# A change to a kernel

A Trainium2 kernel in raw Bass. Each change is traced through the code before it is run; then its result is given, and at the end why.

## The inputs

From the reference program:

~~~python
D_MODEL = 2048
BATCH = 1
SEQ = 256
DEPTH = 1
GLA_HEADS = 4
GLA_DK = (D_MODEL // 2) // GLA_HEADS
GLA_DV = D_MODEL // GLA_HEADS
GLA_GATE_RANK = 16
GLA_GATE_NORMALIZER = 16.0
GLA_CHUNK = 64
MLA_HEADS = 16
MLA_Q_RANK = D_MODEL // 4
MLA_KV_RANK = 512
MLA_NOPE = 128
MLA_ROPE = 64
MLA_V = 128
ROPE_THETA = 10000.0
Q_BLOCK = 128
FFN_HIDDEN = ((8 * D_MODEL // 3 + 255) // 256) * 256
NORM_EPS = 1e-6
N_MOD = 6
IN_WIDTHS = (GLA_HEADS * GLA_DK, GLA_HEADS * GLA_DK, GLA_HEADS * GLA_DV, GLA_HEADS * GLA_DV,
             GLA_GATE_RANK, MLA_Q_RANK, MLA_KV_RANK, MLA_ROPE, D_MODEL, D_MODEL)
IN_TOTAL = sum(IN_WIDTHS)
DEPTH_2 = 2
MEM_LEN = 256
HEAD_DIM = 128
MIX_W = D_MODEL
MEM_HEADS = 4
MEM_W = MEM_HEADS * HEAD_DIM
POOL_W = MIX_W - MEM_W
POOL_WINDOWS = (2, 4, 8, 16)
POOL_GROUPS = len(POOL_WINDOWS)
POOL_GC = POOL_W // POOL_GROUPS
NSA_W = MIX_W - MEM_W
NSA_HEADS = NSA_W // HEAD_DIM
NSA_KV_HEADS = 4
NSA_GROUP = NSA_HEADS // NSA_KV_HEADS
CMP_LEN = 32
def setup_inputs(seed=0):
    out = dict(first_inputs(seed))
    for name, value in second_inputs(seed + 1).items():
        if name != "x":
            out[name + "_2"] = value
    return out
def setup_inputs(seed=0):
    import zlib
    import numpy as np
    out = dict(_drawn_inputs(seed))
    spreads = {}
    factors = {'norm_mix_g': 8.0,
     'gla_onorm_g': 8.0,
     'mla_q_norm_g': 8.0,
     'mla_kv_norm_g': 8.0,
     'norm_ffn_g': 8.0,
     'mem_norm_g_2': 8.0,
     'a_pool_scale_2': 2.737,
     'kv_norm_g_2': 8.0,
     'cmp_pe_2': 4.339}
    for name, (base, spread) in spreads.items():
        noise = np.random.default_rng([zlib.crc32(name.encode()), seed]).standard_normal(out[name].shape)
        drawn = base * np.exp(spread * noise) if base else spread * noise
        out[name] = __import__('jax').numpy.asarray(drawn.astype(out[name].dtype))
    for name, factor in factors.items():
        out[name] = (out[name] * factor).astype(out[name].dtype)
    return out
~~~

## The kernel

This version passes the check below. Parts that the changes do not touch are left out, as marked.

~~~python
import math
from contextlib import ExitStack
import numpy as np
import concourse.bass as bass
from concourse import mybir
F32 = mybir.dt.float32
F32R = mybir.dt.float32r
I32 = mybir.dt.int32
ALU = mybir.AluOpType
ACT = mybir.ActivationFunctionType
AX = mybir.AxisListType
P = 128
S = 256
TT = S // P
D = 2048
# ... lines 16 to 18 left out
EPS = 1e-6
# ... lines 20 to 95 left out
    def __init__(self, name, tiles, kp, kc=4, width=NT, split=True, mode="T", dmas=1, rider=0, late=False, across=False, flat=False):
        self.name, self.tiles, self.kp, self.kc, self.width = name, tiles, kp, kc, width
        self.split, self.mode, self.dmas, self.rider = split, mode, dmas, rider
# ... lines 99 to 103 left out
        self.body, self.turns = (b, tiles // b) if tiles % b == 0 and (b * kp) % 4 == 0 else (tiles, 1)
# ... lines 105 to 118 left out
        self.split, self.rider, self.turns, self.dmas, self.tiles, self.body = True, 0, 1, 1, 1, 1
# ... lines 120 to 172 left out
LAST_BY_HALVES = {"w_out": 1, "nsa_out": 2}
# ... lines 174 to 182 left out
CUT_IN, CUT_AFTER = {}, {}
# ... lines 184 to 200 left out
for _i, _g in enumerate(PRODUCTS):
    _g.r0, _g.p0, _g.s0, _g.t0, _g.a0, _g.d0 = len(LANDED), _p, _s, _t, _a, _d
    _g.at = []
    for _k in range(_g.count):
# ... lines 205 to 217 left out
        for _k, (_q, _, _) in enumerate(_g.pieces):
# ... lines 219 to 222 left out
        for _k in (_s + _g.kp, _s + _g.kp + 1):
# ... lines 224 to 230 left out
    _s += _g.tiles * _g.kp * _g.split
# ... lines 232 to 234 left out
    _g.p1, _g.t1 = _p, _t
    _next = PRODUCTS[_i + 1] if _i + 1 < len(PRODUCTS) else None
    _g.ahead = bool(_g.split and _next and _next.split and (_g.turns == 1 or _next.dmas == 1))
    _g.first_ahead = _i > 0 and PRODUCTS[_i - 1].ahead
# ... lines 239 to 247 stand in the diff
         Norm("nsa", DC, sums="shared"),
         Norm("final2", DC, split=False, sums="rows")]
N = {}
# ... lines 251 to 264 stand in the diff
_a = 0
for _n, _w in ROPES:
    ROPE0[_n] = _a
    _a += _w
N_VEC_DMA = sum((a + w - 1) // P - a // P + 1 for a, w in VECTORS.values())
class Steps:
    def __init__(self, eng, sem):
        self.eng, self.sem, self.n = eng, sem, 0
    def wait(self, ins):
        self.n += 1
        ins.then_inc(self.sem, 1)
        self.eng.wait_ge(self.sem, self.n)
def program(nc, A, out):
    with ExitStack() as ctx:
# ... lines 279 to 283 left out
        RAW, WHI, WLO, XB, HB, OB, BIG, SMALL = (k * KB for k in (0, 32, 48, 64, 80, 112, 144, 192))
# ... lines 285 to 300 left out
        mem_t = at("mem_t", BIG, [P, DC, S])
# ... lines 302 to 367 left out
        kc = at("kc", BIG, [P, NSA_G, S])
# ... lines 369 to 400 left out
        rstd = keep("rstd", [P, S])
        diag = at("diag", rstd_at, [P, TT, P])
# ... lines 403 to 407 left out
        row_sq = keep("row_sq", [P, 2, TT, 4])
        row_both = keep("row_both", [P, 2, 2 * TT])
        row_var, row_rs = row_both[:, 0, :], row_both[:, 1, :]
# ... lines 411 to 417 left out
        misc_ps = [ctx.enter_context(nc.psum_tensor(f"misc_ps{i}", [P, 1024], F32)) for i in range(2)]
        bank = [misc_ps[i // 2][:, (i % 2) * 512:(i % 2 + 1) * 512] for i in range(4)]
# ... lines 420 to 423 left out
        def vec(name, i=0, n=1):
            a, _ = VECTORS[name]
            return cols[:, a + i:a + i + n]
        ident, ones = cst("ident"), cst("ones")
# ... lines 428 to 432 left out
        SCRATCH, SOURCE, DEST, GAIN = {}, {}, {}, {}
        SHIFT = {"mix": mod[:, 0:DC], "ffn": mod[:, 3 * DC:4 * DC]}
        DIAG = {"mix": diag_mix}
        for name_, scr, src_, dst_, gain_ in (
                ("mem0", None, mem_t[:], H_OUT, vec("mem_norm_g_2", 0, DC)),
                ("mem1", None, mem_t[:], (mem_hi, mem_lo), vec("mem_norm_g_2", DC, DC)),
                ("mix", (None, ntmp_b), mem_t[:], H_OUT, gain_eff[:, :]),
                ("cq", o_scr, latent["cq"], (cq_hi, cq_lo), vec("mla_q_norm_g", 0, 4)),
                ("ckv", o_scr, latent["ckv"], (ckv_hi, ckv_lo), vec("mla_kv_norm_g", 0, 4)),
                ("ffn", (None, ntmp_ffn), x, H_OUT, gain_eff[:, :]),
                ("pool", o_scr, x_gained, H_OUT, vec("norm_g_2", 0, DC)),
                ("kv", o_scr, x, H_OUT, vec("kv_norm_g_2", 0, DC)),
# ... lines 445 to 452 stand in the diff
            if name == "nsa":
                return nsa_probs[k % 3]
            return (probs + [mla_probs_2 if name.startswith("mla") else probs_2])[k % 3]
# ... lines 456 to 476 left out
        turn_out = [sem(f"turn_out{i}") for i in range(2)]
        nm_sq, nm_acc, nm_var, nm_std = sem("nm_sq"), sem("nm_acc"), sem("nm_var"), sem("nm_std")
# ... lines 479 to 483 left out
        diag_ready, nm_turned = sem("diag_ready"), sem("nm_turned")
# ... lines 485 to 488 left out
        nm_t, nm_hi, nm_lo, nm_plain = sem("nm_t"), sem("nm_hi"), sem("nm_lo"), sem("nm_plain")
# ... lines 490 to 511 left out
        ffn_in, ffn_down = rows(A["ffn_w_in"][0]), rows(A["ffn_w_down"][0])
# ... lines 513 to 524 left out
            def src(i, tb, g, q):
                cs = slice(c0 + 4 * q, c0 + 4 * q + 4)
                if g.turns > 1:
                    return ffn_down[:, cs, bass.ds(i * (g.body * NT) + tb * NT, NT)]
                return ffn_down[:, cs, tb * NT:tb * NT + NT]
# ... lines 530 to 559 left out
        def turns(eng, g, peel=False):
# ... lines 561 to 566 left out
        def do_next(steps):
            for do in steps:
                if do:
                    do()
                return
# ... lines 572 to 641 left out
        def pair_unit(h, tt, nk, scores, v, apart=1, **rest):
# ... lines 643 to 790 left out
        def _(pool):
# ... lines 792 to 833 left out
            pool.wait_ge(piece_done, G["nsa_zm"].p1)
            pool.dma_start(final_row[:], A["final_g_2"].unsqueeze(0).broadcast_to([P, D])).then_inc(ld_final, 16)
        @block.tensor
# ... lines 837 to 843 stand in the diff
                for i in turns(pe, g, peel):
                    for e_, (tb, q) in enumerate(g.order):
                        ps, tk = psum_tile(g, tb)
# ... lines 847 to 849 left out
                        if g.split:
                            s_ = g.s0 + e_
                            pe.wait_ge(cut_lo, s_ + 1 + per(i, g.body * g.kp))
                            slots = [w_hi[s_ % 2], w_lo[s_ % 2]]
                            passes = [(0, x_hi), (1, x_hi), (0, x_lo)]
                        else:
                            r = ring(g, tb, q)
                            pe.wait_ge(landed[r % 4], LANDED[r] + per(i, 16 * g.body * g.slots // 4))
                            slots, passes = [w_raw[r % 4]], [(0, x_hi)] + ([(0, x_lo)] if x_lo else [])
                        w = [t[:, 0:g.kc * g.width].rearrange("p (c n) -> p c n", c=g.kc) for t in slots]
                        by_halves = g.name in LAST_BY_HALVES and (tb, q) == g.order[-1]
                        if by_halves:
                            for k in range(q * g.kc, q * g.kc + g.kc):
                                for s_, v_ in chunk_ready(k) if tb == 0 and chunk_ready else ():
                                    pe.wait_ge(s_, v_)
                            for tt in range(TT):
                                for c in range(g.kc):
                                    for a, (wi, xx) in enumerate(passes):
                                        last = mm(ps[:, tt * 512:tt * 512 + g.width],
                                                  xx(tb, q * g.kc + c)[:, tt * P:(tt + 1) * P], w[wi][:, c, 0:g.width], False,
# ... lines 870 to 876 stand in the diff
                                for s_, v_ in chunk_ready(k):
                                    pe.wait_ge(s_, v_)
                            for b in range(2 if g.mode == "W" else 0):
                                wb = slice(b * P, (b + 1) * P)
                                mm(ps[:, b * NT:(b + 1) * NT], w[0][:, c, wb], h_both[:, :, k, :], begin, end)
                                last = mm(ps[:, b * NT:b * NT + S], w[1][:, c, wb], h_hi[:, k, :], False, end)
                            for a, (wi, xx) in enumerate(passes if g.mode != "W" else ()):
                                first, final = begin and a == 0, end and a == len(passes) - 1
                                xk = xx(tb, k)
# ... lines 886 to 905 left out
            def woven_products(name, guest_ready, guest_mm, between=()):
                g = G[name]
                for e_, (part, tb, q) in enumerate(g.pieces):
# ... lines 909 to 917 left out
                    hi, lo = (t[CUT_IN[s_]][:, 0:part.kc * part.width].rearrange("p (c n) -> p c n", c=part.kc) for t in (w_hi, w_lo))
                    for c in range(part.kc):
# ... lines 920 to 930 left out
                        for a, (w, x_) in enumerate(((hi, h_hi[:, k, :]), (lo, h_hi[:, k, :]), (hi, h_lo[:, k, :]))):
                            first, final = begin and a == 0, end and a == 2
# ... lines 933 to 959 left out
            def sum_pair(name, j):
                n = N[name]
                pe.wait_ge(nm_sq, n.a0 + j + 1)
                if j == 0 and n.k:
                    pe.wait_ge(nm_var, n.k)
                for e in range(2):
                    last = mm(bank[0][:, 0:S], ones, SCRATCH[name][0][:, j % 2, e * S:(e + 1) * S],
                              j == 0 and e == 0, j == n.n // 2 - 1 and e == 1)
                last.then_inc(nm_acc, 1)
            def norm(name):
                n = N[name]
                if n.sums == "pairs":
# ... lines 972 to 999 stand in the diff
                    k = ROPE0[name] + j
                    if j == 0 and after:
# ... lines 1002 to 1004 left out
                    mm(bank[1 + k % 2][:, 0:t.shape[-1]], rot, t, True, True).then_inc(rp_rot, 1)
                return [lambda j=j, t=t: one(j, t) for j, t in enumerate(chunks)]
            def attention_steps(name, values=None):
                us, u0, f0 = UNITS[name], U0[name], FIN0[name]
                n, fins = len(us), [f0]
                def unit_step(s_):
                    if s_ + 1 < n:
                        e_ = s_ + 1
# ... lines 1013 to 1219 left out
            woven, last = in_next_tile([lambda tb=tb: turn_merged(tb) for tb in range(BLK)], 1, 1)
# ... lines 1221 to 1226 left out
            def turn_residual(name, tb):
# ... lines 1228 to 1243 left out
                src = x_gained if name == "pool" else x
# ... lines 1245 to 1250 left out
            def turn_pair(part, j):
                t, n = G[f"ffn_in{part}"].t0 + 2 * j + 1, pairs_before(part) + j
# ... lines 1253 to 1255 left out
                for c in range(BLK):
                    for tt in range(TT):
                        last = nc.tensor.transpose(misc_ps[0][:, c * S + tt * P:c * S + tt * P + P],
                                                   o_tmp[:, 0, tt * NT + c * P:tt * NT + c * P + P], ident)
                last.then_inc(sw_turned, 1)
            def as_split(part):
# ... lines 1262 to 1268 stand in the diff
            product("pool_u", *h, chunk_ready=as_normed("pool"),
                    between=placed({0: lambda: turn_residual("pool", 3), 3: lambda: spread_roots("pool")}))
            product("pool_u_rest", *h)
# ... lines 1272 to 1276 left out
            def pool_mm(part, tb, k, c, begin, end):
                hi, lo = (t[3][:].rearrange("p (c n) -> p c n", c=3) for t in (w_hi, w_lo))
                for a, (w, x_) in enumerate(((hi, pool_hi), (lo, pool_hi), (hi, pool_lo))):
# ... lines 1280 to 1345 left out
        def _(act):
# ... lines 1347 to 1374 left out
            def cut_in_norm(name, chunk):
                for product_, (norm_, when) in CUT_IN_NORM.items():
                    for e, c in when.items():
                        if norm_ == name and c == chunk and not (e == 0 and G[product_].first_ahead):
                            cut_first(G[product_], e)
# ... lines 1380 to 1383 left out
            def product(name, take=None, between=(), hold=False, later=()):
                g, between = G[name], iter(between)
                if g.split and not g.precut:
                    cut_first(g, 0)
                for i in range(g.turns):
                    for tb in range(g.body):
                        if g.split:
                            first = g.done_at[tb - 1] + 1 if tb else 1
                            for e in range(first, g.done_at[tb] + 1):
                                done = i == 0 and e < g.precut
                                if not done and not (e == g.body * g.kp and i == g.turns - 1 and not g.ahead):
                                    cut(g, i, g.s0 + e, g.p0 + e, ring_of(g, e))
                                let_go(e - first)
                                do_next(between)
                        let_go()
                        if take:
                            held.append((0, lambda i=i, tb=tb: take_tile(g, take, i, tb)))
                        for k, do in enumerate(later):
                            held.append((k + 1, lambda i=i, tb=tb, do=do: do(i * g.body + tb, g)))
                if not hold:
                    let_go()
# ... lines 1405 to 1418 left out
            def copy_to(dst, func=ACT.Copy, scale=1.0, pre=()):
                def take(i, tb, g, ps, tk):
                    for s_, v_ in pre:
                        if tb == 0:
                            act.wait_ge(s_, v_)
                    d = dst(i, tb, g)
                    n = int(np.prod(d.shape[1:]))
                    src = ps[0:d.shape[0], 0:n]
                    if len(d.shape) == 3:
                        src = src.rearrange("p (a b) -> p a b", a=d.shape[1])
                    elif len(d.shape) == 4:
                        src = src.rearrange("p (a b c) -> p a b c", a=d.shape[1], b=d.shape[2])
                    f(d, src, func, scale=scale).then_inc(tk, 1)
                return take
            def chunks(t):
# ... lines 1434 to 1442 stand in the diff
                if j >= 2 or n.m0:
                    act.wait_ge(nm_acc, n.m0 + max(j - 1, 0))
                f(sq[:, j % 2, :].rearrange("p (a b) -> p a b", a=2), SOURCE[name](slice(2 * j, 2 * j + 2)),
                  ACT.Square).then_inc(nm_sq, 1)
            def sums(name):
                n = N[name]
                if n.sums == "shared":
                    return
                if n.sums == "pairs":
                    for j in range(n.n // 2):
                        square_pair(name, j)
                act.wait_ge(nm_var, n.k + 1)
                if n.sums == "rows":
                    w = 2 * TT if name == "pool" else TT
                    f(row_rs[:, 0:w], row_var[:, 0:w], ACT.Sqrt).then_inc(nm_std, 1)
# ... lines 1458 to 1475 stand in the diff
            def square_rows(name, src, kind, t, tiles=range(TT)):
                for tt in tiles:
                    k = N[name].a0 + (2 * TT * t + TT * kind if name == "pool" else TT * t) + tt
                    if k:
# ... lines 1480 to 1485 stand in the diff
                f(row_rs[:, tt:tt + 1], row_var[:, tt:tt + 1], ACT.Sqrt).then_inc(nm_std, 1)
                act.wait_ge(diag_ready, n.diag0 + tt + 1)
                act.wait_ge(row_gained, 8 + tt)
                f(out_rows[:, tt, D // 2:D], out_rows[:, tt, D // 2:D], ACT.Copy, scale=row_rs[:, tt:tt + 1]).then_inc(out_ready[1], 1)
            def squares(name):
                def of_x(tb, g):
                    t = g.t0 + tb
                    if g.name in LAST_BY_HALVES and tb == g.tiles - 1:
                        act.wait_ge(half_added, LAST_BY_HALVES[g.name])
# ... lines 1495 to 1500 stand in the diff
                            act.wait_ge(taken[t % 2], t // 2 + 1)
                        square_rows(name, x, 0, tb, [1])
                        return
                    if name in ("ffn", "pool"):
                        act.wait_ge(row_added, {"ffn": 0, "pool": 8}[name] + tb + 1)
# ... lines 1506 to 1657 left out
            def head_high(hd):
                act.wait_ge(gl_turned, hd + 1)
                for c in range(BLK):
                    f(o_hi[:, BLK * hd + c, :], misc_ps[0][:, c * S:(c + 1) * S], ACT.Copy,
                      scale=vec("gla_onorm_g", c)).then_inc(gl_high, 1)
            woven, last = in_next_tile([lambda hd=hd: head_high(hd) for hd in range(GLA_H)], 1, 1)
# ... lines 1664 to 1680 left out
            def latent_high(name):
                act.wait_ge(lat_turned, 1 + (name == "ckv"))
                hi = DEST[name][0]
# ... lines 1684 to 1698 left out
            def merged_high(tb):
                act.wait_ge(wo_turned, tb + 1)
                f(h_hi[:, BLK * tb:BLK * tb + BLK, :], misc_ps[0][:].rearrange("p (a b) -> p a b", a=BLK),
                  ACT.Copy).then_inc(wo_high, 1)
# ... lines 1703 to 1709 stand in the diff
                        return
                    n = pairs_before(part) + tb // 2
                    if n:
# ... lines 1713 to 1715 left out
            def residual_high(name, tb):
# ... lines 1717 to 1719 left out
                for c in range(BLK):
                    k = BLK * tb + c
                    f(h_hi[:, k, :], misc_ps[(tb + 1) % 2 if name == "nsa" else 0][:, c * S:(c + 1) * S], ACT.Copy, scale=GAIN[name][:, k:k + 1]).then_inc(nm_hi, 1)
# ... lines 1723 to 1817 left out
        def _(dve):
            v = nc.vector
            own = Steps(dve, dve_step)
            def f32(t):
                return t.bitcast(F32)
# ... lines 1823 to 1830 left out
            def cut_in_norm(name, chunk):
                for product_, (norm_, when) in CUT_IN_NORM.items():
                    for e, c in when.items():
                        if norm_ == name and c == chunk and not (e == 0 and G[product_].first_ahead):
                            cut_first(G[product_], e)
# ... lines 1836 to 1839 left out
            def product(name, take=None, between=(), hold=False):
                g, between = G[name], iter(between)
                if g.split and not g.precut:
                    cut_first(g, 0)
                for i in range(g.turns):
                    for tb in range(g.body):
                        if g.split:
                            first = g.done_at[tb - 1] + 1 if tb else 1
                            for e in range(first, g.done_at[tb] + 1):
                                q = e - tb * g.kp
                                done = i == 0 and e < g.precut
                                for s, n in AFTER[name][e - 1] if name in AFTER and e > CUT_EARLY.get(name, 0) else ():
                                    strip_piece(s, n)
                                if has_ada(g, tb, q - 1):
                                    ada_piece(g, i, tb, q - 1)
                                if not done and not (e == g.body * g.kp and i == g.turns - 1 and not g.ahead):
                                    cut(g, i, g.s0 + e, g.p0 + e, ring_of(g, e))
                                if e == first:
                                    let_go()
                                do_next(between)
                        let_go()
                        if take:
                            held.append(lambda i=i, tb=tb: take(i, tb, g, *psum_tile(g, tb)))
                if not hold:
                    let_go()
# ... lines 1865 to 1882 left out
            def ada_piece(g, i, tb, q):
# ... lines 1884 to 1892 left out
                for c in range(4):
# ... lines 1894 to 1896 left out
                    else:
# ... lines 1898 to 1901 left out
                        ins = v.scalar_tensor_tensor(acc, w[:, c, :], c_act[:, k:k + 1], acc, ALU.mult, ALU.add)
# ... lines 1903 to 1906 left out
            def strip_piece(s, n):
# ... lines 1908 to 1913 left out
                for c in range(nc_):
# ... lines 1915 to 1917 left out
                    else:
                        dve.wait_ge(strip_step, ops + c)
                        ins = v.scalar_tensor_tensor(acc, w[:, c, :], c_act[:, k:k + 1], acc, ALU.mult, ALU.add)
# ... lines 1921 to 1929 left out
            def strip_mod(s):
                dve.wait_ge(strip_sum, s + 1)
                src = bank[(3, 2, 3)[s]]
                c0, c1 = STRIPS[s][0] // P, sum(STRIPS[s]) // P
                two = lambda t: t.rearrange("p (a b) -> p a b", a=2)[:, :, c0:c1]
                v.tensor_tensor(two(mod[:, 0:2 * DC]), two(src[:, 0:2 * DC]), two(vec("ada_b", 0, 2 * DC)), ALU.add).then_inc(mod_ready, 1)
                mod_takes[0] += 1
                dve.wait_ge(mod_ready, mod_takes[0])
                v.scalar_tensor_tensor(gain_eff[:, c0:c1], mod[:, DC + c0:DC + c1], 1.0, vec("norm_mix_g", c0, c1 - c0),
                                       ALU.add, ALU.mult).then_inc(gain_ready, 1)
            def gain(name, part, c0=0, c1=DC):
                own.wait(v.scalar_tensor_tensor(gain_eff[:, c0:c1], mod[:, part * DC + c0:part * DC + c1], 1.0,
                                                vec(name, c0, c1 - c0), ALU.add, ALU.mult))
            def in_chunks(t, n=BLK):
# ... lines 1944 to 1952 stand in the diff
                    dve.wait_ge(nm_std, n.k)
                width = P * (n.n // GLA_H if n.sums == "heads" else n.n)
                v.tensor_scalar(var_, src, 1.0 / width, EPS, ALU.mult, ALU.add).then_inc(nm_var, 1)
                dve.wait_ge(nm_std, n.k + 1)
                own.wait(v.reciprocal(rs, rs))
            def row_roots(n):
                dve.wait_ge(nm_sq, n.a0 + (16 if n.name == "pool" else 8))
                if n.k:
                    dve.wait_ge(nm_std, n.k)
                both_sums = n.name == "pool"
                w = TT * (1 + both_sums)
                m = row_var[:, TT * both_sums:TT * both_sums + TT]
                own.wait(v.tensor_reduce(row_var[:, 0:w].rearrange("p (a b) -> p a b", b=TT),
                                         row_sq[:, 0:1 + both_sums], AX.X, ALU.add))
                if both_sums:
                    first = row_var[:, 0:TT]
                    own.wait(v.tensor_scalar(first, first, 1.0 / D, EPS, ALU.mult, ALU.add))
                    own.wait(v.tensor_scalar(m, m, 1.0 / D, None, ALU.mult))
                    v.scalar_tensor_tensor(m, first, EPS, m, ALU.mult, ALU.add).then_inc(nm_var, 1)
                else:
                    v.tensor_scalar(m, m, 1.0 / D, EPS, ALU.mult, ALU.add).then_inc(nm_var, 1)
                dve.wait_ge(nm_std, n.k + 1)
                ins = v.reciprocal(row_rs[:, 0:w], row_rs[:, 0:w])
                own.wait(ins)
                d = DIAG.get(n.name, diag)
                for tt in range(TT):
# ... lines 1979 to 2028 stand in the diff
                    dve.wait_ge(rp_rot, k + 1)
                    own.wait(v.tensor_tensor(var[:], bank[1 + k % 2][:, 0:S], rope_sin[:], ALU.mult))
                    own.wait(v.tensor_tensor(t, t, rope_cos[:], ALU.mult))
                    v.tensor_tensor(t, t, var[:], ALU.add).then_inc(rp_done, 1)
                    dve.wait_ge(rp_done, k + 1)
                return [lambda j=j, t=t: one(j, t) for j, t in enumerate(chunks)]
            def turn_heads(t, cos=None, sin=None):
                n = t.shape[1]
                cos, sin = ((tab if tab is not None else full[0:32, :].unsqueeze(1).broadcast_to([32, n, S]))
                            for tab, full in ((cos, rope_cos), (sin, rope_sin)))
                tmp = head_turned[:, 0:n * t.shape[2]].rearrange("p (a b) -> p a b", a=n)
                own.wait(v.stream_shuffle(tmp, t, [(k + 16) % 32 for k in range(32)]))
                own.wait(v.tensor_tensor(tmp, tmp, sin, ALU.mult))
# ... lines 2042 to 2061 left out
            def attention_steps(name):
                us, u0, fins = UNITS[name], U0[name], [FIN0[name]]
                n = len(us)
                def unit_step(s_):
                    if 0 <= s_ - 4 < n and us[s_ - 4]["last"]:
# ... lines 2067 to 2069 left out
                        hi, lo = o_hi[:, pair, u["q"]], o_lo[:, pair, u["q"]]
# ... lines 2071 to 2086 left out
                    if 0 <= s_ < n:
# ... lines 2088 to 2094 left out
                            ins = v.tensor_scalar(p, sc, u["scale"], None, ALU.mult)
                        else:
                            ins = v.scalar_tensor_tensor(p, sc, u["scale"], both(u["add"]), ALU.mult, ALU.add)
# ... lines 2098 to 2252 left out
            def head_low(hd):
                for c in range(BLK):
                    if c % 2 == 0:
                        dve.wait_ge(gl_high, BLK * hd + c + 2)
                    ins = v.scalar_tensor_tensor(o_lo[:, BLK * hd + c, :], misc_ps[0][:, c * S:(c + 1) * S],
# ... lines 2258 to 2315 left out
            woven, last = in_next_tile([lambda tb=tb: merged_low(tb) for tb in range(BLK)], 2, 1)
# ... lines 2317 to 2319 left out
            def residual(name, gated=False, gain=None):
                sums_, gains = {"w_out": 0, "ffn_down0": 4, "ffn_down1": 8}.get(name), {"ffn_down1": 0, "nsa_out": 4}.get(name)
                def halves_of_last(tb, g, ps, tk):
                    cs, n, t = slice(tb * NT, (tb + 1) * NT), LAST_BY_HALVES[name], g.t0 + tb
                    for tt in range(TT):
# ... lines 2325 to 2329 left out
                        if gated:
                            ins = v.tensor_tensor(gated_sum[:, tt, :], half, gate_row[:, cs], ALU.mult)
                            if tt == 0:
                                own.wait(ins)
# ... lines 2334 to 2339 stand in the diff
                            else:
                                ins.then_inc(row_added, 1)
                                dve.wait_ge(row_added, sums_ + tb + 1)
                        else:
                            ins = v.tensor_tensor(x[:, tt, cs], x[:, tt, cs], half, ALU.add)
# ... lines 2345 to 2363 left out
                def take(i, tb, g, ps, tk):
# ... lines 2365 to 2370 left out
                    rows = ps[:].rearrange("p (t n) -> p t n", t=TT)
# ... lines 2372 to 2384 left out
                    if gain is not None:
                        dst, k = gain
                        if k == 0:
                            dve.wait_ge(ld_part[tb % 2], 16 * (tb // 2) + 16)
                        elif tb == 0:
# ... lines 2390 to 2392 left out
                            t = g.t0 + tb
                            dve.wait_ge(taken[t % 2], t // 2 + 1)
                        v.tensor_tensor(dst[:, :, cs], x[:, :, cs], row.unsqueeze(1).broadcast_to([P, TT, NT]),
# ... lines 2396 to 2402 stand in the diff
                tile_is_done(dve, g, i, tb)
                last_taken(dve, g, i, tb)
                t = o_tmp[:, 0, :]
                v.tensor_tensor(t, ps[:], t, ALU.mult).then_inc(tk, 1)
            def residual_low(name, tb):
                n = N[name]
                for c in range(BLK):
                    k = BLK * tb + c
                    if c % 2 == 0:
                        dve.wait_ge(nm_hi, n.c0 + k + 2)
                    src = misc_ps[(tb + 1) % 2 if name == "nsa" else 0]
                    v.scalar_tensor_tensor(h_lo[:, k, :], src[:, c * S:(c + 1) * S], GAIN[name][:, k:k + 1],
                                           f32(h_hi[:, k, :]), ALU.mult, ALU.subtract).then_inc(nm_lo, 1)
# ... lines 2416 to 2422 left out
            def wide_sum(t, c0=0, norms=0):
                def take(i, tb, g, ps, tk):
# ... lines 2425 to 2429 left out
                    if norms:
                        own.wait(ins)
                        ins = v.tensor_tensor(d, d, rstd[:].unsqueeze(1).broadcast_to([P, 2, S]), ALU.mult)
# ... lines 2433 to 2441 left out
            for part in range(2):
                woven, last = in_next_pair([lambda j=j: pair_low(part, j) for j in range(FFN_PARTS[part])], 2)
# ... lines 2444 to 2463 left out
            def centre(g_):
# ... lines 2465 to 2469 left out
                ins = v.scalar_tensor_tensor(run_b[:, cs, :], s_[:, cs, :], 0.5 ** (g_ + 1), u_t[:, cs, :],
# ... lines 2471 to 2571 left out
~~~

## The check

Each version is built for the chip and then run in the instruction-level simulator with its race detector on. The run must end, and the outputs must be finite and agree with the reference within bounds. A version can fail by a data race, a semaphore race, a deadlock, NaN or inf, wrong values, a read of memory that it has not written, or a refusal by the build. The simulator fills memory that was never written with NaN and refuses most reads of bytes that still belong to an earlier tile.

## Change 1, to the kernel above

~~~diff
--- before.py
+++ after.py
@@ -239,9 +239,11 @@
     _g.precut = len(CUT_IN_NORM[_g.name][1]) if _g.name in CUT_IN_NORM else CUT_EARLY.get(_g.name, int(_g.first_ahead))
     G[_g.name] = _g
 ADA_TILES = _a
+HALVED = 4
 class Norm:
     def __init__(self, name, n, split=True, sums="pairs", turns=False, tmp=False):
         self.name, self.n, self.split, self.sums, self.turns, self.tmp = name, n, split, sums, turns, tmp
+        self.halved = HALVED if turns else 0
 NORMS = [Norm("mem0", DC, sums="rows"), Norm("mem1", DC, sums="shared"), Norm("mix", DC, sums="rows", tmp=True),
          Norm("gla", DC, split=False, sums="heads"), Norm("cq", QR // P, sums="latent"), Norm("ckv", KVR // P, sums="latent"),
          Norm("ffn", DC, sums="rows", turns=True, tmp=True), Norm("pool", DC, sums="rows"), Norm("kv", DC, sums="rows"),
@@ -251,14 +253,14 @@
 _a = _c = _k = _m = _pl = _tm = _tu = _di = 0
 for _g in NORMS:
     _g.k, _g.a0, _g.m0, _g.c0, _g.plain0, _g.tmp0, _g.turn0, _g.diag0 = _k, _a, _m, _c, _pl, _tm, _tu, _di
-    _k += _g.sums != "shared"
+    _k += (_g.sums != "shared") + (_g.halved > 0)
     _a += {"pairs": _g.n // 2, "rows": 16 if _g.name == "pool" else 8, "shared": 0, "heads": GLA_H * TT, "latent": TT}[_g.sums]
     _m += {"pairs": _g.n // 2, "rows": 0, "shared": 0, "heads": 0, "latent": 0}[_g.sums]
-    _c += _g.n * _g.split
+    _c += (_g.n + _g.halved) * _g.split
     _pl += _g.n * (not _g.split)
-    _tm += _g.n * _g.tmp
-    _tu += _g.n // 2 * _g.turns
-    _di += _g.sums == "rows"
+    _tm += (_g.n + _g.halved) * _g.tmp
+    _tu += (_g.halved * TT + (_g.n - _g.halved) // 2) * _g.turns
+    _di += (_g.sums == "rows") * (TT if _g.halved else 1)
     N[_g.name] = _g
 ROPES = [("mla_kr", 2), ("mla_q0", BLK), ("mla_q1", BLK)]
 ROPE0 = {}
@@ -445,8 +447,15 @@
                 ("nsa", o_scr, x, H_OUT, vec("norm_g_2", DC, DC))):
             SCRATCH[name_], DEST[name_], GAIN[name_] = scr, dst_, gain_
             SOURCE[name_] = src_ if N[name_].turns else (lambda c, t=src_: t[:, c, :])
+        def low_of(name, c):
+            n = N[name]
+            return n.c0 + (n.halved * (TT - 1) if c < n.halved else n.halved) + c + 1
         def turned_chunk(name, c):
             return bank[c // 2 % 3][:, c % 2 * S:c % 2 * S + S]
+        def norm_units(name):
+            n = N[name]
+            return ([(c, slice(tt * P, (tt + 1) * P)) for tt in range(TT) for c in range(n.halved)] +
+                    [(c, slice(0, S)) for c in range(n.halved, n.n)])
         gate_store = nc.dram_tensor("gate_store", (2, D), F32, kind="Internal").ap()
         mem_store = [nc.dram_tensor(f"mem_store{i}", (P, 2, 1024), F32, kind="Internal").ap() for i in range(2)]
         def probs_of(name, k):
@@ -837,7 +846,7 @@
         def _(pe):
             def mm(o, l, r, start, stop):
                 return nc.tensor.matmul(o, l, r, start=start, stop=stop, skip_group_check=True)
-            def product(name, x_hi, x_lo=None, ready=(), chunk_ready=None, between=(), peel=False):
+            def product(name, x_hi, x_lo=None, ready=(), chunk_ready=None, between=(), peel=False, first_halves=None):
                 g, between = G[name], iter(between)
                 for s_, v_ in ready:
                     pe.wait_ge(s_, v_)
@@ -870,7 +879,15 @@
                                                   c == g.kc - 1 and a == len(passes) - 1)
                                 if tt == 0:
                                     last.then_inc(half_done, 1)
-                        for c in range(0 if by_halves else g.kc):
+                        halved = first_halves is not None and e_ == 0
+                        for tt in range(TT if halved else 0):
+                            for c in range(g.kc):
+                                for s_, v_ in first_halves(tt, c):
+                                    pe.wait_ge(s_, v_)
+                                for a, (wi, xx) in enumerate(passes):
+                                    last = mm(ps[:, tt * 512:tt * 512 + g.width],
+                                              xx(tb, c)[:, tt * P:(tt + 1) * P], w[wi][:, c, 0:g.width], c == 0 and a == 0, False)
+                        for c in range(0 if by_halves or halved else g.kc):
                             k = q * g.kc + c
                             begin, end = k == 0, k == g.kp * g.kc - 1
                             if tb == 0 and chunk_ready and (not peel or isinstance(i, int)):
@@ -972,28 +989,37 @@
                     for j in range(n.n // 2):
                         sum_pair(name, j)
             def turn_rows(name, g):
-                n = N[name]
-                pe.wait_ge(diag_ready, n.diag0 + (n.sums == "rows"))
                 if g >= 3:
-                    pe.wait_ge(nm_lo, n.c0 + 2 * (g - 3) + 2)
+                    pe.wait_ge(nm_lo, low_of(name, 2 * (g - 3) + 1))
                 for j in range(2):
                     for tt in range(TT):
                         c = 2 * g + j
-                        out_, in_ = turned_chunk(name, c)[:, tt * P:(tt + 1) * P], SOURCE[name][:, tt, c * P:(c + 1) * P]
-                        if n.sums == "shared":
-                            last = nc.tensor.transpose(out_, in_, ident)
-                        else:
-                            last = mm(out_, in_, diag[:, tt, :], j == 0 and tt == 0, True)
+                        last = mm(turned_chunk(name, c)[:, tt * P:(tt + 1) * P], SOURCE[name][:, tt, c * P:(c + 1) * P],
+                                  diag[:, tt, :], j == 0 and tt == 0, True)
                 last.then_inc(nm_turned, 1)
+            def turn_half(name, tt):
+                n = N[name]
+                pe.wait_ge(diag_ready, n.diag0 + tt + 1)
+                for c in range(n.halved):
+                    mm(turned_chunk(name, c)[:, tt * P:(tt + 1) * P], SOURCE[name][:, tt, c * P:(c + 1) * P],
+                       diag[:, tt, :], c % 2 == 0 and tt == 0, True).then_inc(nm_turned, 1)
+            def half_ready(name):
+                def ready(tt, c):
+                    n = N[name]
+                    if (tt, c) == (0, n.halved // 2):
+                        turn_half(name, 1)
+                    if tt and c % 2:
+                        turn_rows(name, n.halved // 2 + c // 2)
+                    return [(nm_lo, n.c0 + tt * n.halved + c + 1)]
+                return ready
             def turned_norm(name):
-                for _ in range({"ffn": 5}.get(name, 0)):
+                for _ in range(2):
                     mm(bank[0], ident, const[:, 0:512], True, True)
-                for g in range(2):
-                    turn_rows(name, g)
+                turn_half(name, 0)
                 def chunk_ready(k):
                     if k % 2 and k // 2 + 2 < N[name].n // 2:
                         turn_rows(name, k // 2 + 2)
-                    return [(nm_lo, N[name].c0 + k + 1)]
+                    return [(nm_lo, low_of(name, k))]
                 return chunk_ready
             def rotations(name, rot, chunks, after=None):
                 def one(j, t):
@@ -1262,7 +1288,8 @@
                 return lambda k: [(sw_ready, pairs_before(part) + k // BLK + 1)] if k % BLK == 0 else []
             for part in range(2):
                 woven, last = in_next_pair([lambda j=j: turn_pair(part, j) for j in range(FFN_PARTS[part])], 1)
-                product(f"ffn_in{part}", *h, chunk_ready=None if part else turned_norm("ffn"), between=woven)
+                product(f"ffn_in{part}", *h, chunk_ready=None if part else turned_norm("ffn"), between=woven,
+                        first_halves=None if part else half_ready("ffn"))
                 if part:
                     last = placed({1: last[-1], **{5 * tb + 6: lambda tb=tb: turn_residual("pool", tb) for tb in range(3)}})
                 product(f"ffn_down{part}", of(sw_hi), of(sw_lo), chunk_ready=as_split(part), between=last, peel=True)
@@ -1434,9 +1461,6 @@
                 return lambda i, tb, g: t[:, bass.ds(per(i, g.body * BLK) + tb * BLK, BLK), :]
             def columns(t):
                 return lambda i, tb, g: t[:, :, bass.ds(per(i, g.body * NT) + tb * NT, NT)]
-            def norm(name):
-                sums(name)
-                apply(name)
             def square_pair(name, j):
                 n = N[name]
                 sq = SCRATCH[name][0]
@@ -1458,18 +1482,12 @@
                 else:
                     f(rstd[:], var[:], ACT.Sqrt).then_inc(nm_std, 1)
             def apply(name):
-                n = N[name]
+                n, hi = N[name], DEST[name][0]
                 cut_in_norm(name, -1)
-                if n.split:
-                    hi = DEST[name][0]
-                    for c in range(n.n):
-                        if name.startswith("mem"):
-                            if c % 4 == 0:
-                                act.wait_ge(turn_out[c // 4 % 2], c // 8 + 1)
-                            f(hi[:, c, :], mem_t[:, c, :], ACT.Copy, scale=GAIN[name][:, c:c + 1]).then_inc(nm_hi, 1)
-                        else:
-                            act.wait_ge(nm_t, n.tmp0 + c + 1)
-                            f(hi[:, c, :], SCRATCH[name][1][:, c % 2, :], ACT.Copy).then_inc(nm_hi, 1)
+                for j, (c, ts) in enumerate(norm_units(name)):
+                    act.wait_ge(nm_t, n.tmp0 + j + 1)
+                    f(hi[:, c, ts], SCRATCH[name][1][:, c % 2, ts], ACT.Copy).then_inc(nm_hi, 1)
+                    if ts.stop == S:
                         cut_in_norm(name, c)
             def root_table():
                 f(stats[:, 17:18], half_pi, ACT.Sqrt)
@@ -1480,6 +1498,9 @@
                         act.wait_ge(nm_sq, k)
                     f(sq_out[:], src[:, tt, t * NT:(t + 1) * NT], ACT.Square,
                       accum_out=row_sq[:, kind, tt, t:t + 1]).then_inc(nm_sq, 1)
+            def half_root(name, tt):
+                act.wait_ge(nm_var, N[name].k + tt + 1)
+                f(row_rs[:, tt:tt + 1], row_var[:, tt:tt + 1], ACT.Sqrt).then_inc(nm_std, 1)
             def scale_out(tt):
                 n = N["final2"]
                 act.wait_ge(nm_var, n.k + tt + 1)
@@ -1495,6 +1516,8 @@
                         square_rows(name, x, 0, tb, [0])
                         if name == "final2":
                             scale_out(0)
+                        else:
+                            half_root(name, 0)
                         if name == "ffn":
                             act.wait_ge(row_added, tb + 1)
                         else:
@@ -1703,7 +1726,8 @@
             woven, last = in_next_tile([lambda tb=tb: merged_high(tb) for tb in range(BLK)], 2, 1)
             product("mla_wo", between=drain + woven[3:])
             product("w_out", between=last, later=squares("ffn"))
-            norm("ffn")
+            half_root("ffn", 1)
+            apply("ffn")
             def silu_gate(part):
                 def take(i, tb, g, ps, tk):
                     if tb % 2:
@@ -1944,9 +1968,6 @@
                 return t.rearrange("p (a b) -> p a b", a=n)
             def some(t, i, tb, g, n=BLK):
                 return t[:, bass.ds(per(i, g.body * n) + tb * n, n), :]
-            def norm(name):
-                sums(name)
-                apply(name)
             def root_mean_square(n, rs, var_, src):
                 dve.wait_ge(nm_acc, n.m0 + {"pairs": n.n // 2}.get(n.sums, 1))
                 if n.k:
@@ -1979,50 +2000,46 @@
                     k = TT * both_sums + tt
                     ins = v.tensor_scalar(d[:, tt, :], ident, row_rs[:, k:k + 1], None, ALU.mult)
                 ins.then_inc(diag_ready, 1)
+            def half_variance(name, tt):
+                n, m = N[name], row_var[:, tt:tt + 1]
+                dve.wait_ge(nm_sq, n.a0 + 7 + tt)
+                if tt == 0:
+                    dve.wait_ge(nm_std, n.k)
+                own.wait(v.tensor_reduce(m, row_sq[:, 0, tt, :], AX.X, ALU.add))
+                v.tensor_scalar(m, m, 1.0 / D, EPS, ALU.mult, ALU.add).then_inc(nm_var, 1)
+            def half_diagonal(name, tt):
+                r = row_rs[:, tt:tt + 1]
+                dve.wait_ge(nm_std, N[name].k + tt + 1)
+                own.wait(v.reciprocal(r, r))
+                v.tensor_scalar(diag[:, tt, :], ident, r, None, ALU.mult).then_inc(diag_ready, 1)
             def sums(name):
                 n = N[name]
                 if n.sums == "rows":
                     row_roots(n)
                 elif n.sums != "shared":
                     root_mean_square(n, rstd[:], var[:], bank[0][:, 0:S])
-            def apply(name, between=(), before={}):
-                n, between = N[name], iter(between)
-                src, gain = SOURCE[name], GAIN[name]
+            def apply(name):
+                n, units, (hi, lo) = N[name], norm_units(name), DEST[name]
+                gain, shift, tmp = GAIN[name], SHIFT[name], SCRATCH[name][1]
+                half_diagonal(name, 0)
                 cut_in_norm(name, -1)
-                hi, lo = DEST[name]
-                shift = SHIFT.get(name)
-                if not n.tmp:
-                    for c in range(n.n):
-                        dve.wait_ge(nm_hi, n.c0 + c + 1)
-                        v.scalar_tensor_tensor(lo[:, c, :], src(c), gain[:, c:c + 1],
-                                               f32(hi[:, c, :]), ALU.mult, ALU.subtract).then_inc(nm_lo, 1)
-                        cut_in_norm(name, c)
-                    return
-                tmp = SCRATCH[name][1]
-                for c in range(n.n + 1):
-                    if c in before:
-                        before[c]()
-                    if c < n.n:
-                        if n.c0 + c:
-                            dve.wait_ge(nm_lo, n.c0 + max(c - 1, 0))
-                        if n.turns:
-                            dve.wait_ge(nm_turned, n.turn0 + c // 2 + 1)
-                        if shift is None and n.turns:
-                            ins = v.scalar_tensor_tensor(tmp[:, c % 2, :], turned_chunk(name, c), gain[:, c:c + 1], rstd[:],
-                                                         ALU.mult, ALU.mult)
-                        elif shift is None:
-                            ins = v.scalar_tensor_tensor(tmp[:, c % 2, :], src(c), gain[:, c:c + 1], rstd[:], ALU.mult, ALU.mult)
-                        else:
-                            ins = v.tensor_scalar(tmp[:, c % 2, :], turned_chunk(name, c) if n.turns else src(c),
-                                                  gain[:, c:c + 1], shift[:, c:c + 1], ALU.mult, ALU.add)
-                        ins.then_inc(nm_t, 1)
-                    if c:
-                        e = c - 1
-                        dve.wait_ge(nm_hi, n.c0 + e + 1)
-                        v.tensor_tensor(lo[:, e, :], tmp[:, e % 2, :], f32(hi[:, e, :]), ALU.subtract).then_inc(nm_lo, 1)
-                        cut_in_norm(name, e)
-                        if e % 2:
-                            do_next(between)
+                for j in range(len(units) + 1):
+                    if j < len(units):
+                        c, ts = units[j]
+                        dve.wait_ge(nm_lo, n.c0 + max(j - 1, 0))
+                        dve.wait_ge(nm_turned, n.turn0 + (j if j < TT * n.halved else TT * n.halved + (c - n.halved) // 2) + 1)
+                        v.tensor_scalar(tmp[:, c % 2, ts], turned_chunk(name, c)[:, ts], gain[:, c:c + 1], shift[:, c:c + 1],
+                                        ALU.mult, ALU.add).then_inc(nm_t, 1)
+                    if j:
+                        c, ts = units[j - 1]
+                        dve.wait_ge(nm_hi, n.c0 + j)
+                        v.tensor_tensor(lo[:, c, ts], tmp[:, c % 2, ts], f32(hi[:, c, ts]), ALU.subtract).then_inc(nm_lo, 1)
+                        if ts.stop == S:
+                            cut_in_norm(name, c)
+                    if j == 0:
+                        half_variance(name, 1)
+                    elif j == 1:
+                        half_diagonal(name, 1)
             def rotations(name, chunks):
                 def one(j, t):
                     k = ROPE0[name] + j
@@ -2334,6 +2351,7 @@
                             else:
                                 ins.then_inc(tk, 1)
                                 dve.wait_ge(taken[t % 2], t // 2 + 1)
+                                half_variance("ffn", 0)
                             ins = v.tensor_tensor(x[:, tt, cs], x[:, tt, cs], gated_sum[:, tt, :], ALU.add)
                             if tt == 0:
                                 ins.then_inc(half_added, 1)
@@ -2396,7 +2414,7 @@
                                         ALU.mult).then_inc(row_gained, 1)
                 return take
             product("w_out", residual("w_out", gated=True), between=last)
-            norm("ffn")
+            apply("ffn")
             def up(i, tb, g, ps, tk):
                 if tb % 2 == 0:
                     return
~~~

### Trace

1. Hunks in order.
 - Tables: `HALVED = 4`; `halved` is 4 for "ffn", the only printed norm with `turns=True`. The strides of `nm_std`/`nm_var`, `nm_lo`/`nm_hi`, `nm_t`, `nm_turned` and `diag_ready` change.
 - `low_of` and `norm_units`: counts and units for `h_hi`, `h_lo` and `tmp`.
 - PE `product`: a `first_halves` path over `ps[:, tt * 512:...]` for `e_ == 0`.
 - PE `turn_rows`, `turn_half`, `half_ready`, `turned_norm`: banks 0 to 2 of `misc_ps`, `diag`, `nm_turned`. Dummy matmuls go from five to two.
 - The call of `ffn_in0` gains `first_halves`.
 - ACT: `norm` removed, `apply` rewritten by units, `half_root` added and called from `squares`.
 - DVE: `norm` removed, `half_variance` and `half_diagonal` added, `apply` rewritten, `half_variance("ffn", 0)` placed inside `halves_of_last`.

2. Table counts. Units for "ffn" are 2*4 + 12 = 20, and `_c` and `_tm` grow by 16+4 = 20. Turns: PE increments 4+4 per half, then once for each g = 2..7, total 14; `_tu` grows by 4*2 + 12//2 = 14. Variances, roots and diagonals are two each, matching `_k` and `_di`. `low_of(c<4)` = c0+4+c+1, which is unit 4+c; `low_of(c>=4)` = c0+4+c+1, which is unit 8+(c-4). All agree.

3. Can the half sums deadlock? At the last w_out tile, DVE finishes the tt=0 add and increments `half_added`. ACT squares row half 0, the seventh square, so `nm_sq` reaches a0+7. DVE in its tt=1 turn runs `half_variance("ffn", 0)`, which waits exactly a0+7, and `nm_var` reaches k+1. ACT's `half_root(name, 0)` waits that and raises `nm_std` to k+1, then waits `row_added`, which DVE supplies afterwards. ACT then makes square a0+8. DVE's `apply` begins with `half_diagonal(name, 0)` on `nm_std` k+1. No cycle. The `else` branch in `squares` is reached only for names in `LAST_BY_HALVES` (w_out and nsa_out); "final2" takes the other branch, and the gated branch holding `half_variance` is the w_out one as printed.

4. Does the second half close? DVE j=0 waits `nm_turned` turn0+1, reads unit 0, then runs `half_variance(name, 1)` on a0+8. ACT's `half_root("ffn", 1)` stands before its `apply`, so `nm_std` k+2 needs only DVE's j=0. ACT then makes unit 0's high part, and DVE j=1 writes low 0 and runs `half_diagonal(name, 1)`, so `diag_ready` reaches diag0+2. PE needs that at `(tt, c) == (0, 2)`, after `nm_lo` c0+2. DVE reaches j=3 with turns 1..4, all from `turn_half(0)`; j=4 needs turn 5, from `turn_half(1)`, whose waits are already met. No cycle.

5. Later turns. `half_ready(1,1)` issues `turn_rows(2)` into bank 2 with no wait. `half_ready(1,3)` issues g=3 into bank 0, waiting `low_of(1)` = c0+6, hence after units 4 and 5. Then k=5 issues g=4 into bank 1 after `low_of(3)` = c0+8; k=11 issues g=7. `nm_turned` 9 to 14 come in the order that DVE waits for them. These pair turns keep a bank whole: one increment after both chunks and both halves.

6. `tmp` reuse. Unit 2 writes `tmp[:, 0, 0:128]` after `nm_lo` c0+1, so unit 0 is read out. Unit 8 writes `tmp[:, 0, :]` after c0+7, covering unit 6 and unit 2. Unit 9 waits c0+8, covering unit 7. `diag[:, 1, :]` is written while PE may read only `diag[:, 0, :]`. Closed.

7. Accumulation flags in the turned banks. In `turn_half(0)` the even chunk starts and clears the bank's bits; c=1 lands on clear bits in columns 256:384 and overwrites. `turn_half(1)` never starts and finds columns 128:256 and 384:512 still clear, so it overwrites. Bits behave per quadrant and column, as the Trainium skill's PSUM page states. Each product writes all 128 partitions, so values are right. In `product`, each tt starts at `c == 0 and a == 0` in its own bank at `tt * 512`. Closed, taking the left-out N path to use the same layout.

8. Who may touch bank 0 while `turn_half(0)` runs? Chunks 0 and 1 both map to `bank[c // 2 % 3]` = bank 0, at columns 0:256 and 256:512. PE now executes:
 - c=0: matmul to bank 0, columns 0:128, `.then_inc(nm_turned, 1)`
 - c=1: matmul to bank 0, columns 256:384, `.then_inc(nm_turned, 1)`

 DVE at j=0 waits `n.turn0 + (j ...) + 1` = turn0+1, then `v.tensor_scalar(... turned_chunk(name, c)[:, ts] ...)` reads bank 0, columns 0:128, all partitions. Its other wait, `nm_lo` at n.c0, was met by earlier norms. Is there an order between that read and PE's c=1 write? PE waits nothing between c=0 and c=1, and DVE waits only for c=0. They are unordered, one write and one read in the same bank and quadrants. The old `turn_rows` incremented once, after both chunks, and its next writer of a bank waited `nm_lo` for the bank's last chunk.

9. Are disjoint columns enough? The Trainium skill's PSUM page says a TensorE write and a VectorE read in one bank and quadrant collide even at different columns, with no arbitration, and asks that semaphores guard by bank × quadrant. The surrounding code keeps that rule: `residual_low` waits `n.c0 + k + 2` on even c, so DVE enters a bank only after ACT has finished both of its chunks.

10. The same gap elsewhere. At unit 2 (bank 1, turn0+3), PE may still be writing c=3 in bank 1. At `half_ready(0,2)` PE knows only `nm_lo` c0+2, while DVE's unit 3 read of bank 1, columns 256:384, is released by that same c0+2; PE's `turn_half(1)` writes c=2 at bank 1, columns 128:256, without waiting for it. At unit 4, DVE reads bank 0, columns 128:256, after turn0+5 while PE writes c=1 to 384:512 in bank 0. Four places share the fault.

11. Remaining places. The two dummies write bank 0 before any new wait, as the five did; `turn_half(0)` is held by `diag_ready`, which DVE raises after its own earlier reads. Any callers of the removed `norm` and of the trimmed `apply` for other norms would be in left-out lines, so nothing is drawn from them. New operands are legal: DVE reads one PSUM tensor per `tensor_scalar`, and ACT roots a [128,1] SBUF column.

12. Weighing. Counts, flags and waits close, and no deadlock is found. The one fault is bank ordering: `nm_turned` now counts single chunks, so DVE reads a bank that PE is still filling. The first instance is unit 0 against c=1 in bank 0, missing its order on every schedule. The forecast is a PSUM bank conflict reported as a data race; the remaining doubt is whether accesses to disjoint columns are flagged.

Verdict before the run: it fails with a data race (chance of passing: 20 in 100).

### Result

The version failed with a data race.

~~~text
PsumBankConflict: PSUM bank conflict (core 0): DVE READ(misc_ps0) and the earlier PE WRITE(misc_ps0) both use PSUM bank 4, partitions 0-31, and nothing orders them: the earlier instruction is PE instruction #5474 and engine DVE is only synchronized with PE instructions through #5473.
Prior Instruction I-7387 :  PE Matmult out=[dt.float32@misc_ps0_set+256:[[1024, 128], [1, 128]]] in=[dt.float32@diag_172_set:[[256, 128], [1, 128]], dt.float32@x_60_set+128:[[4096, 128], [1, 128]]] start_tensor_calc=False stop_tensor_calc=True tile_size=(128, 128) tile_position=(0, 0)  update:S[nm_turned]++1
Current Instruction I-21158 : DVE TensorScalarPtr wait:S[nm_turned]>=1 out=[dt.float32@ntmp_ffn_120_set:[[512, 128], [1, 128]]] in=[dt.float32@misc_ps0_set:[[1024, 128], [1, 128]], dt.float32@gain_eff_166_set:[[16, 128], [1, 1]], dt.float32@mod_165_set+48:[[96, 128], [1, 1]]] op0=AluOpType.mult reverse0=False op1=AluOpType.add reverse1=False apply_transpose=False is_tensor_scalar_addr=False is_scalar_tensor_tensor=False is_tensor_tensor_scan=False negate_second_output=False  update:S[nm_t]++1
~~~

## Trying a fix

Steps 8 to 10 found it: PE #5474 (I-7387) is chunk 1 at `misc_ps0`+256, bank 4; DVE's I-21158 is unit 0, released by `nm_turned>=1`, hence #5473. Both directions need whole-bank waits: DVE for each pair's second turn, `turn_half(1)` for both earlier reads.

~~~diff
--- before.py
+++ after.py
@@ -1002,4 +1002,6 @@
                 pe.wait_ge(diag_ready, n.diag0 + tt + 1)
                 for c in range(n.halved):
+                    if tt and c % 2 == 0:
+                        pe.wait_ge(nm_lo, n.c0 + c + 2)
                     mm(turned_chunk(name, c)[:, tt * P:(tt + 1) * P], SOURCE[name][:, tt, c * P:(c + 1) * P],
                        diag[:, tt, :], c % 2 == 0 and tt == 0, True).then_inc(nm_turned, 1)
@@ -2028,5 +2030,5 @@
                         c, ts = units[j]
                         dve.wait_ge(nm_lo, n.c0 + max(j - 1, 0))
-                        dve.wait_ge(nm_turned, n.turn0 + (j if j < TT * n.halved else TT * n.halved + (c - n.halved) // 2) + 1)
+                        dve.wait_ge(nm_turned, n.turn0 + (j // 2 * 2 + 1 if j < TT * n.halved else TT * n.halved + (c - n.halved) // 2) + 1)
                         v.tensor_scalar(tmp[:, c % 2, ts], turned_chunk(name, c)[:, ts], gain[:, c:c + 1], shift[:, c:c + 1],
                                         ALU.mult, ALU.add).then_inc(nm_t, 1)
~~~

Units 0 to 7 now wait for turns 2, 4, 6 and 8, and PE refills bank 1 only after `nm_lo` c0+4. The new wait could deadlock, but turns 5 and 6 precede it: they release DVE's j=4, which writes low 3 and supplies c0+4. Totals stay unchanged. Later pair turns already wait for whole banks. What remains is a fault in left-out lines that the first conflict hid, such as the N path's layout. Chance of passing: 85 in 100.

The patched version passed the check.

The run confirms that the patched version passes the check, first of all without the conflict; it was not run on a chip. The patch cures the fault and keeps the change. It gives up DVE's unit 0 beside PE's c=1 write, and the like in later pairs. Since `turn_half(1)` runs before the product of chunk 2's first half, that product now also waits for `nm_lo` c0+4. At c=0 the new `nm_lo` wait repeats what `half_ready(0, 1)` already waited for. The two waits were not run singly, so neither alone is proven.

## Why change 1 failed

The deciding rule is the Trainium skill's PSUM page: guard by bank × quadrant, because a TensorE write and a VectorE read there collide even at disjoint columns.

A chip can be harmed when the accesses overlap: the page reports `PSUM_COLLISION`, status 1004 and wrong data for colliding reads. That is not run here.

The trace in hindsight. The forecast was right, and step 8 decided it. One count is false. Step 10, "Four places share the fault": there are five. Unit 6 waits turn0+7 and reads bank 1, columns 128:256, while PE's c=3 write to columns 384:512, the turn0+8 one, is unordered with it. The further places are not run separately; the patched version's waits order all five. The result settles step 12's doubt: disjoint columns are flagged. The counts of 14 turns and 20 units recompute, and the patch leaves them. Step 7 rested on the left-out N path, and step 11 left any callers of the removed `norm` open; the patched version shares both and passes.

To carry over. When a change alters what a semaphore count covers in PSUM, for instance single matmuls instead of whole banks, check for each access whether another engine can still have an access to the same bank × quadrant outstanding, even at other columns, and whether each refill waits for the last read there.
